# A change to a kernel

A Trainium2 kernel in raw Bass. Each change is traced through the code before it is run; then its result is given, and at the end why.

## The inputs

From the reference program:

~~~python
D_MODEL = 1024
BATCH = 1
SEQ = 1024
DEPTH = 2
N_MEM = 256
D_MAIN = D_MODEL
N_POOL_GROUPS = 4
POOL_WINDOWS = (2, 4, 8, 16)
POOL_GROUP = D_MAIN // N_POOL_GROUPS
FOX_HEADS = 16
FOX_HEAD_DIM = D_MAIN // FOX_HEADS
MEM_HEADS = 4
MEM_HEAD_DIM = 128
D_MEM = MEM_HEADS * MEM_HEAD_DIM
D_MIX = D_MAIN + D_MEM
D_IN = 2 * D_MIX
N_A = DEPTH // 2
N_B = DEPTH - N_A
Q_BLOCK = 128
ALPHA = (2 * DEPTH) ** 0.25
BETA = (8 * DEPTH) ** -0.25
LN_EPS = 1e-5
DEPTH_2 = 1
MIX_WIDTH = D_MODEL
GMLP_WIDTH = MIX_WIDTH // 2
RWKV_WIDTH = MIX_WIDTH - GMLP_WIDTH
HEAD_DIM = 64
GMLP_HEADS = GMLP_WIDTH // HEAD_DIM
RWKV_HEADS = RWKV_WIDTH // HEAD_DIM
CHUNK = 128
DECAY_LORA = 32
ICLR_LORA = 32
GATE_LORA = 96
RWKV_PROJ = 3 * RWKV_WIDTH + DECAY_LORA + ICLR_LORA + GATE_LORA
IN_WIDTH = 2 * GMLP_WIDTH + RWKV_PROJ
N_GROUPS = 4
EXPERTS_PER_GROUP = 8
N_EXPERTS = N_GROUPS * EXPERTS_PER_GROUP
TOP_K = 2
EXPERT_HIDDEN = 512
MOE_BLOCK = 128
RMS_EPS = 1e-6
GN_EPS = 64e-5
def setup_inputs(seed=0):
    out = dict(first_inputs(seed))
    for name, value in second_inputs(seed + 1).items():
        if name != "x":
            out[name + "_2"] = value
    return out
def setup_inputs(seed=0):
    import zlib
    import numpy as np
    out = dict(_drawn_inputs(seed))
    spreads = {}
    factors = {'mem': 2.888,
     'w_mem_kv': 2.747,
     'pool_scale': 3.359,
     'ada_b_2': 4.137,
     'norm1_g_2': 3.245,
     'gmlp_ln_w_2': 8.0,
     'gmlp_ln_b_2': 8.0,
     'gmlp_bs_2': 3.234,
     'rwkv_w2_2': 8.0,
     'rwkv_k_k_2': 21.809,
     'rwkv_k_a_2': 4.827,
     'rwkv_gn_w_2': 8.0,
     'rwkv_gn_b_2': 39.903,
     'norm2_g_2': 3.248,
     'router_group_b_2': 8.0,
     'router_expert_b_2': 25.15}
    for name, (base, spread) in spreads.items():
        noise = np.random.default_rng([zlib.crc32(name.encode()), seed]).standard_normal(out[name].shape)
        drawn = base * np.exp(spread * noise) if base else spread * noise
        out[name] = __import__('jax').numpy.asarray(drawn.astype(out[name].dtype))
    for name, factor in factors.items():
        out[name] = (out[name] * factor).astype(out[name].dtype)
    return out
~~~

## The kernel

This version passes the check below. Parts that the changes do not touch are left out, as marked.

~~~python
import math
from contextlib import ExitStack
import concourse.bass as bass
from concourse import mybir
F32 = mybir.dt.float32
F32R = mybir.dt.float32r
BF16 = mybir.dt.bfloat16
I32 = mybir.dt.int32
U32 = mybir.dt.uint32
ALU = mybir.AluOpType
ACT = mybir.ActivationFunctionType
X = mybir.AxisListType.X
P = 128
D = 1024
S = 1024
NT = S // P
ND = D // P
# ... lines 18 to 24 left out
N_MEM = 256
NM = N_MEM // P
# ... lines 27 to 37 left out
        self.banks, self.full, self.free = banks, full, free
        self.n, self.at = 0, {}
    def take(self, key):
        self.at[key] = self.n
        self.n += 1
        before = self.n - len(self.banks)
        return self.banks[self.at[key] % len(self.banks)], (before if before > 0 else None)
    def next(self):
        before = self.n + 1 - len(self.banks)
        return self.banks[self.n % len(self.banks)], (before if before > 0 else None)
    def nth(self, key):
        return self.at[key] + 1
# ... lines 50 to 53 left out
        self.sem, self.n = sem, 0
# ... lines 55 to 60 left out
        self.nc, self.ctx = nc, ctx
        self.of_stage = None
    def sem(self, name):
        if self.of_stage is None:
            return self.ctx.enter_context(self.nc.semaphore(name))
        self.of_stage.append(self.nc.alloc_semaphore(name=name))
        return self.of_stage[-1]
# ... lines 68 to 73 left out
    def sb(self, name, shape, dt=F32, ctx=None, **options):
        return (ctx or self.ctx).enter_context(self.nc.sbuf_tensor(name, shape, dt, **options))
# ... lines 76 to 79 left out
    bank, free = ring.next()
# ... lines 81 to 83 left out
class SplitX:
    def __init__(self, nc, E, name):
        self.nc, self.E = nc, E
        self.hi_set = E.sem(name + "_x_hi_set")
# ... lines 88 to 90 left out
    def rest(self, dve):
        E = self.E
        for d in range(ND):
            dve.wait_ge(self.hi_set, d + 1)
            self.nc.vector.tensor_tensor(E.x_lo[:, d, :], E.xT[:, d, :], E.x_hi[:, d, :].bitcast(F32), ALU.subtract)
class SplitProducts:
    def __init__(self, nc, E, name, st, used):
        self.nc, self.E, self.used = nc, E, used
        self.slots = [E.sb(f"{name}_{i}", [P, ND, P], ctx=st) for i in range(2)]
        self.landed = [E.sem(f"{name}_landed{i}") for i in range(2)]
        self.hi, self.lo = ([E.sb(f"{name}_{x}{i}", [P, ND, P], F32R, ctx=st) for i in range(2)] for x in ("hi", "lo"))
        self.hi_set, self.split = E.sem(name + "_hi_set"), E.sem(name + "_split")
        self.ahead = len(E.w0_hi)
    def load(self, sp, n, src):
        if n >= self.ahead + 2:
            sp.wait_ge(self.split, n - self.ahead - 1)
        sp.dma_start(self.slots[n % 2][:], src).then_inc(self.landed[n % 2], 16)
    def split_weights(self, pool, end):
        for n in range(self.ahead, end):
# ... lines 110 to 112 left out
            pool.wait_ge(self.landed[b], 16 * ((n - self.ahead) // 2 + 1))
            self.nc.gpsimd.tensor_copy(self.hi[b][:], self.slots[b][:]).then_inc(self.hi_set, 1)
            pool.wait_ge(self.hi_set, n - self.ahead + 1)
            self.nc.gpsimd.tensor_tensor(self.lo[b][:], self.slots[b][:], self.hi[b][:].bitcast(F32), ALU.subtract).then_inc(self.split, 1)
    def project(self, pe, bank, n, hf):
        E, cols = self.E, slice(hf * HALF, (hf + 1) * HALF)
# ... lines 119 to 128 left out
def stage_constants(nc, E, A):
    with ExitStack() as st:
        mem_rows = E.sb("mem_rows", [P, NM, D], ctx=st)
# ... lines 132 to 138 stand in the diff
        small_landed = E.sem("small_landed")
        const_set = E.sem("const_set")
        groups = [("mem", m, h) for m in range(NM) for h in range(2)]
        groups += [("x", t, h) for t in range(NT) for h in range(2)]
# ... lines 143 to 149 stand in the diff
                sp.dma_start(E.pool_scale[:], A["pool_scale_cols"]).then_inc(small_landed, 16)
# ... lines 151 to 156 left out
            def _(pool):
                nc.gpsimd.memset(E.ident[:], 0.0).then_inc(id_set, 1)
                nc.gpsimd.memset(E.causal[:], 0.0).then_inc(id_set, 1)
                pool.wait_ge(id_set, 2)
                nc.gpsimd.affine_select(out=E.ident[:], in_=E.ident[:], compare_op=ALU.not_equal, fill=1.0, base=0,
                                        pattern=[[-1, P]], channel_multiplier=1).then_inc(id_set, 1)
                nc.gpsimd.affine_select(out=E.causal[:], in_=E.causal[:], compare_op=ALU.is_ge, fill=MASKED, base=0,
                                        pattern=[[-1, P]], channel_multiplier=1).then_inc(id_set, 1)
                for g, w in enumerate(POOL_WINDOWS):
                    nc.gpsimd.iota(E.icount[:, g, :], pattern=[[1, PAD]], base=1, channel_multiplier=0,
                                   allow_small_or_imprecise_dtypes=True).then_inc(const_set, 1)
            @block.tensor
# ... lines 169 to 176 stand in the diff
                        pe.wait_ge(x_landed2, 16)
# ... lines 178 to 180 left out
                    rows = mem_rows if what == "mem" else x_rows
# ... lines 182 to 209 left out
def stage_memory_kv(nc, E, A):
    with ExitStack() as st:
        halves, landed = E.kv_w, E.kv_landed
        ring = Ring(E.banks, E.sem("mkv_full"), E.sem("mkv_free"))
        split = SplitX(nc, E, "kv")
        with nc.Block() as block:
# ... lines 216 to 247 left out
            def _(pool):
                hi_set = E.sem("w0_first_hi_set")
# ... lines 250 to 259 left out
        self.nc, self.E, self.ringA, self.ringD = nc, E, ringA, ringD
# ... lines 261 to 352 left out
        ringA = Ring(E.banks[0:4], E.sem("l0A_full"), E.sem("l0A_free"))
        ringD = Ring(E.banks[4:8], E.sem("l0D_full"), E.sem("l0D_free"))
# ... lines 355 to 488 left out
        self.nc, self.E, self.ring, self.rows_set, self.to, self.scale, self.shift = nc, E, ring, rows_set, to, scale, shift
        self.rows = [E.sb(f"{name}_rows{i}", [P, D], ctx=st) for i in range(2)]
# ... lines 491 to 526 left out
def stage_out(nc, E, A, layer, rows_in, rows_out, modulate=False, whole=NY):
# ... lines 528 to 552 left out
        ringD = Ring(E.banks[0:4], E.sem("outD_full" + n), E.sem("outD_free" + n))
        ringA = Ring(E.banks[4:8], E.sem("outA_full" + n), E.sem("outA_free" + n))
# ... lines 555 to 702 left out
class Forget:
    def __init__(self, nc, E, A, ring, room, st):
        self.nc, self.E, self.A, self.ring = nc, E, A, ring
# ... lines 706 to 709 left out
        self.landed, self.stored = E.sem("wf_landed"), E.sem("cum_stored")
# ... lines 711 to 724 left out
        nc, E = self.nc, self.E
# ... lines 726 to 734 left out
    def softplus(self, act):
        nc, e, of = self.nc, self.e, self.set
# ... lines 737 to 742 left out
    def biased(self, dve, link):
        V, ring, of = self.nc.vector, self.ring, self.set
# ... lines 745 to 751 left out
    def sums(self, dve, link):
        V, of = self.nc.vector, self.set
# ... lines 754 to 757 left out
def stage_fox(nc, E, A):
# ... lines 759 to 761 left out
    with ExitStack() as st:
        land = E.sb("w1_land", [P, ND, P], ctx=st)
        w_hi, w_lo = E.w1_hi, E.w1_lo
# ... lines 765 to 775 left out
        ident, causal = (E.sb(f"fox_{x}", [P, P], BF16, ctx=st) for x in ("ident", "causal"))
# ... lines 777 to 794 left out
        of_slot = {}
# ... lines 796 to 818 left out
        def values_of(n):
# ... lines 820 to 826 stand in the diff
                def project(k, d0, d1):
# ... lines 828 to 905 left out
            def _(sp):
                def load_w(m):
                    wait(sp, w_split, m - FIRST)
                    sp.dma_start(land[:], columns(*loads[m])).then_inc(w_landed, 16)
                def load_ncum(hd):
                    if hd >= 2:
                        sp.wait_ge(score_free, 2 * (NT * (hd // 2) - 1) + hd % 2 + 1)
# ... lines 913 to 920 stand in the diff
                        for j in range(2):
                            load_ncum(2 * loads[m][1] + j)
                wo_rows = A["w_out"][1].rearrange("(c p) n -> p c n", p=P)
# ... lines 924 to 932 stand in the diff
                nc.gpsimd.tensor_copy(causal[:], E.causal[:]).then_inc(mask_set, 1)
                for m in range(FIRST, len(loads)):
# ... lines 935 to 937 left out
                    nc.gpsimd.tensor_copy(w_hi[b][:], land[:]).then_inc(w_hi_set, 1)
                    pool.wait_ge(w_hi_set, m - FIRST + 1)
                    nc.gpsimd.tensor_tensor(w_lo[b][:], land[:], w_hi[b][:].bitcast(F32), ALU.subtract).then_inc(w_split, 1)
# ... lines 941 to 1055 left out
def stage_memory_and_gates(nc, E, A, layer):
    n = f"{layer}"
    with ExitStack() as st:
        NW = 4
        with ExitStack() as raw:
            w = E.w1 + [E.sb(f"wm_{i}", [P, ND, P], ctx=raw) for i in range(2, NW)]
        w_lo = E.w1_lo + [E.sb(f"wm_lo{i}", [P, ND, P], F32R, ctx=st) for i in range(2, NW)]
        w_hi = E.w1_hi
        landed = E.w1_landed + [E.sem(f"wm_landed{i}") for i in range(2, NW)]
        w_hi_set, w_split = E.sem("wm_hi_set"), E.sem("wm_split")
        qT = [E.sb(f"mem_qT{i}", [P, S], ctx=st) for i in range(2)]
        ringA = Ring(E.banks[0:4], E.sem("mA_full"), E.sem("mA_free"))
        ringD = Ring(E.banks[4:8], E.sem("mD_full"), E.sem("mD_free"))
        attn = MemoryAttention(nc, E, layer, ringA, ringD, st)
        mod = Modulation(nc, E, A, ringD, st)
# ... lines 1071 to 1250 left out
HD = 64
NPAIR = RW // P
C = 64
# ... lines 1254 to 1266 left out
        self.nc, self.E, self.A, self.ring = nc, E, A, ring
        self.w = [E.sb(f"ada_{i}", [P, self.HD_, HALF], ctx=st) for i in range(2)]
        self.landed = [E.sem(f"ada_landed{i}") for i in range(2)]
# ... lines 1270 to 1273 left out
        self.rows = [E.sb(f"gate_rows{i}", [P, HALF], ctx=st) for i in range(2)]
# ... lines 1275 to 1278 left out
        A, gain = self.A, self.gain
        for to, src in ((self.c_cols[:], A["c_2_cols"]), (self.b[:], A["ada_b_2_cols"]),
                        (gain[:, 0:ND], A["norm1_g_2_cols"]), (gain[:, ND:2 * ND], A["norm2_g_2_cols"])):
# ... lines 1282 to 1302 left out
        V, to = self.nc.vector, self.sum[g % self.SUMS][:]
# ... lines 1304 to 1321 left out
        nc, E, part = self.nc, self.E, self.sum[g % self.SUMS]
        bank, free = self.ring.take(("ada", g))
# ... lines 1324 to 1331 left out
    def take(self, dve, link, g):
        V, E, ring = self.nc.vector, self.E, self.ring
        dve.wait_ge(ring.full, ring.nth(("ada", g)))
        bank = ring.bank(("ada", g))
        if g in self.GATES:
            i, hf = self.GATES.index(g) // 2, g % 2
            dve.wait_ge(self.b_landed[hf], 16 * (i + 1))
            link(dve, V.tensor_tensor(self.rows[hf][:], bank[:], self.rows[hf][:], ALU.add))
            dve.sem_inc(ring.free, 1)
            dve.sem_inc(self.rows_set, 1)
        else:
            V.tensor_tensor(E.mod[:, 4 * g:4 * g + 4], bank[:, 0:4], self.b[:, 4 * g:4 * g + 4], ALU.add).then_inc(ring.free, 1)
    def gains(self, dve, link):
        V, E, ring = self.nc.vector, self.E, self.ring
# ... lines 1346 to 1349 left out
def stage_rwkv_pairs(nc, E, A):
    with ExitStack() as st:
        NW = 3
# ... lines 1353 to 1373 left out
        full = E.sb("m_full", [P, P], ctx=st)
# ... lines 1375 to 1379 left out
        W = NT * C
        abT, akT, rbT, rkT, Xm, XT, T1 = (E.sb(x, [P, 2, W], ctx=st) for x in ("abT", "akT", "rbT", "rkT", "Xm", "XT", "LX"))
        L = E.sb("L", [P, LEVELS, 2, W], ctx=st)
        aAV, GH = (E.sb(x, [P, 2, NT, 2 * HD], ctx=st) for x in ("aAV", "GH"))
# ... lines 1384 to 1386 left out
        ringA = Ring(E.banks[0:4], E.sem("rwA_full"), E.sem("rwA_free"))
        ringD = Ring(E.banks[4:8], E.sem("rwD_full"), E.sem("rwD_free"))
# ... lines 1389 to 1394 stand in the diff
        win = w_in[:, :, 2 * GW:]
        KIND = "rkv"
        fill = {("small", 0): 1, ("first", 0): 3}
        for c in range(NPAIR):
            fill |= {("X", c): 1, ("ak", c): 1, ("GH", c): 1, ("N", c): 1}
# ... lines 1400 to 1423 left out
        chunks = [(t, slice(q * C, (q + 1) * C)) for t in range(NT) for q in range(2)]
        of = lambda t: slice(t * C, (t + 1) * C)
        other = lambda rows: slice(C - rows.start, P - rows.start)
        with nc.Block() as block:
            @block.tensor
            def _(pe):
                def take(ring, key):
                    bank, free = ring.take(key)
# ... lines 1432 to 1437 stand in the diff
                            bank = take(ringA, ("lora", i, hf))
# ... lines 1439 to 1534 left out
                def tail(c):
# ... lines 1536 to 1546 left out
                    pe.wait_ge(ringA.free, ringA.nth(("GH", c, 1, 1)))
                    heads = [slice(j * HD, (j + 1) * HD) for j in range(2)]
                    halves = [slice(q * C, (q + 1) * C) for q in range(2)]
                    of_tiles = [(q, rows, j, o) for q, rows in enumerate(halves) for j, o in enumerate(heads)]
# ... lines 1551 to 1557 left out
                    for t in range(NT):
                        for q, rows, j, o in of_tiles:
                            nc.tensor.matmul(banks[q][o, of(t)], tok["b"][rows, t, o], GH[rows, j, t, HD:2 * HD], start=True, stop=False)
                        for q, rows, j, o in of_tiles:
                            last = nc.tensor.matmul(banks[q][o, of(t)], tok["k"][rows, t, o], tok["v"][rows, t, o], start=False, stop=True)
# ... lines 1563 to 1574 stand in the diff
                            for j in range(2):
                                cols = slice((t % UNITS) * P + j * HD, (t % UNITS) * P + (j + 1) * HD)
                                for rows in halves:
                                    nc.tensor.matmul(bank[rows, cols], rbT[rows, j, of(t)], GH[rows, j, t, HD:2 * HD], start=True, stop=False)
# ... lines 1579 to 1584 stand in the diff
                for name, *args in script:
# ... lines 1586 to 1588 left out
            def _(sp):
# ... lines 1590 to 1618 left out
                        load(m)
# ... lines 1620 to 1625 stand in the diff
                def tail(c):
                    fill_("GH", c)
                    fill_("N", c)
                    sp.wait_ge(ringD.free, ringD.nth(("Q", c, 1)))
                    sp.wait_ge(ringA.free, ringA.nth(("Yi", c, 1)))
# ... lines 1631 to 1636 stand in the diff
                load_uv(0)
# ... lines 1638 to 1656 left out
                for name, *args in script:
                    if name in steps:
                        steps[name](*args)
                    if name == "fill" and args[0] == "level" and args[1] == NPAIR - 1:
# ... lines 1661 to 1666 stand in the diff
            @block.gpsimd
# ... lines 1668 to 1720 left out
            def _(act):
                def got(key):
# ... lines 1723 to 1728 stand in the diff
                            if i > 0 and hf == 0:
# ... lines 1730 to 1939 left out
                        V.tensor_tensor(chunk(QTs, q), u3(ringD.bank(("Q", c, q))), chunk(r[c % 2][:], q), ALU.add).then_inc(ringD.free, 1)
# ... lines 1941 to 1951 left out
EXPERTS = N_GROUPS * PER_GROUP
TOP_K = 2
EH = 512
ASSIGNED = S * TOP_K
OVER = (ASSIGNED - 1) // P
BLOCKS = EXPERTS + OVER
LOOPED = EXPERTS + 1
def stage_mix(nc, E, A, rows_in, rows_out, normed_out):
    H = GW // HD
    NR = N_GROUPS + EXPERTS
    with ExitStack() as st:
        sb = lambda name, shape, dt=F32: E.sb(name, shape, dt, ctx=st)
# ... lines 1964 to 1971 left out
        STREAMS = ("n", "mt", "uv", "qt", "yi", "v")
        stream = {x: [sb(f"s_{x}{i}", [P, 2 * GW if x == "uv" else 512]) for i in range(2)] for x in STREAMS}
        landed = {x: [E.sem(f"s_{x}_landed{i}") for i in range(2)] for x in STREAMS}
# ... lines 1975 to 1993 left out
        ringA = Ring(E.banks[0:2], E.sem("mixA_full"), E.sem("mixA_free"))
        ringO = Ring(E.banks[2:4], E.sem("mixO_full"), E.sem("mixO_free"))
        ringD = Ring(E.banks[4:8], E.sem("mixD_full"), E.sem("mixD_free"))
# ... lines 1997 to 2003 left out
        with nc.Block() as block:
            @block.tensor
            def _(pe):
                def take(ring, key):
                    bank, free = ring.take(key)
                    wait(pe, ring.free, free)
                    return bank
# ... lines 2011 to 2146 left out
                    sp.wait_ge(sems["rows"], t + 1)
# ... lines 2148 to 2179 left out
            def _(pool):
                pool.wait_ge(w_landed["ws"], 16)
                nc.gpsimd.affine_select(out=ws[:], in_=ws[:], compare_op=ALU.is_ge, fill=0.0, base=0,
                                        pattern=[[0, H], [-1, P]], channel_multiplier=1).then_inc(sems["tril"], 1)
            @block.scalar
            def _(act):
                def got(key):
                    act.wait_ge(ringA.full, ringA.nth(key))
                    return ringA.bank(key)
# ... lines 2189 to 2232 left out
            def _(dve):
# ... lines 2234 to 2238 left out
                def got(key):
                    dve.wait_ge(ringD.full, ringD.nth(key))
                    return ringD.bank(key)
# ... lines 2242 to 2329 left out
                        ins.then_inc(sems["rows"], 1)
# ... lines 2331 to 2344 left out
                for t in range(NT + 5):
# ... lines 2346 to 2367 left out
                    if 5 <= t:
                        V.tensor_tensor(E.logits[:, t - 5, :], got(("r", t - 5))[:, 0:NR], E.rb[:], ALU.add).then_inc(ringD.free, 1)
# ... lines 2370 to 2374 left out
UP_PIECES, DOWN_PIECES = ("g0", "g1", "u0", "u1"), ("d0", "d1")
PIECES = UP_PIECES + DOWN_PIECES
SPLIT_PIECES = ("g0", "g1", "u0", "u1", "d0", "d1")
def stage_experts(nc, E, A, normed, x_rows):
    NR = N_GROUPS + EXPERTS
    with ExitStack() as st:
        sb = lambda name, shape, dt=F32: E.sb(name, shape, dt, ctx=st)
# ... lines 2382 to 2390 left out
        ovexp = sb("ovexp", [P, OVER + 1])
        iota_j = sb("iota_j", [P, P])
        before = sb("before", [P, P])
        token_id = sb("token_id", [P, NT])
        slot, part_i, block_i = (sb(x, [P, NT], I32) for x in ("slot", "part_i", "block_i"))
# ... lines 2396 to 2408 stand in the diff
        x_hi, x_lo = [sb("e_x_hi0", [P, ND, P], F32R), odd[1]], [sb("e_x_lo0", [P, ND, P], F32R), odd[2]]
# ... lines 2410 to 2420 left out
        R = {x: E.sem("route_" + x) for x in ("consts", "gsub", "gexp", "ssub", "sexp", "both", "ranks", "places", "table", "idx", "over", "masks", "at_weight", "of_slot", "xm0", "xh0", "xl0", "xm1")}
        two = lambda name: [E.sem(f"{name}{i}") for i in range(2)]
        xg_in, y_out = (two(x) for x in ("xg_landed", "y_stored"))
        landed, hi_set, lo_set = ({x: E.sem(f"{n}_{x}") for x in SPLIT_PIECES} for n in ("landed", "hi_set", "lo_set"))
# ... lines 2425 to 2427 left out
        O = {x: E.sem("over_" + x) for x in steps + ("hi_set", "lo_set", "xg_landed", "y_stored", "through")}
        gate_b, up_b, xT_b, hT_b, down_b, rank_b = E.banks[0], E.banks[1], E.banks[2:4], E.banks[4], E.banks[5:7], E.banks[7]
# ... lines 2430 to 2433 left out
        def piece_of(x, e):
            n = (NHC if x[0] == "d" else ND) // 2
            half = int(x[1])
            return views[x[0]][bass.ds(e, 1), :, half * n:(half + 1) * n, :].rearrange("o p c n -> p (o c) n")
        def chunks(ap, x):
# ... lines 2439 to 2444 stand in the diff
        def blocks_in_turn(eng, step):
# ... lines 2446 to 2452 left out
        def blocks_filled(eng):
            eng.wait_ge(R["over"], 1)
            return eng.value_load(n_over[0:1, 0:1], min_val=0, max_val=OVER)
        def further_blocks(eng, filled, begin, step, end=None):
# ... lines 2457 to 2462 left out
        with nc.Block() as block:
            @block.sync
            def _(sp):
                first_over = []
                def expert(b):
                    if isinstance(b, int) and b == EXPERTS:
                        if not first_over:
                            sp.wait_ge(R["over"], 1)
                            first_over.append(sp.value_load(ovexp_i[0:1, 0:1], min_val=0, max_val=EXPERTS - 1))
# ... lines 2472 to 2479 stand in the diff
                sp.wait_ge(xg_in[0], 16)
                for x in UP_PIECES:
# ... lines 2482 to 2484 left out
                def step(b, s):
                    last = isinstance(b, int) and b + 2 >= LOOPED
                    if not last:
                        for x in UP_PIECES:
                            load(x, b + 2)
                    if not (isinstance(b, int) and b + 1 >= LOOPED):
# ... lines 2491 to 2497 stand in the diff
                    e = sp.value_load(ovexp_i[0:1, bass.ds(j + 1, 1)], min_val=0, max_val=EXPERTS - 1)
                    for x in SPLIT_PIECES:
                        sp.dma_start(chunks(land[x][:], x), piece_of(x, e)).then_inc(landed[x], 16)
                blocks_in_turn(sp, step)
# ... lines 2502 to 2508 stand in the diff
# ... lines 2509 to 2516 left out
            def _(pe):
# ... lines 2518 to 2525 left out
                nc.tensor.matmul(rank_b[:, 0:NT * EXPERTS], before_r, flat, start=True, stop=True).then_inc(R["ranks"], 1)
# ... lines 2527 to 2603 left out
                def down_of(b):
                    pe.wait_ge(M["h_lo_set"], b + 1)
                    need(pe, M["y_set"], b)
                    down(M["down_full"], lambda x: pe.wait_ge(lo_set[x], b + 1), lambda x: kept_in(x, b))
                blocks_in_turn(pe, step)
                filled = blocks_filled(pe)
# ... lines 2610 to 2612 left out
                def further(j):
                    split = lambda x: pe.wait_ge(O["lo_set"], j * len(SPLIT_PIECES) + SPLIT_PIECES.index(x) + 1)
# ... lines 2615 to 2627 left out
                further_blocks(pe, filled, lambda: pe.wait_ge(M["y_set"], LOOPED), further)
            @block.gpsimd
            def _(pool):
                own = E.sem("route_pool")
                nc.gpsimd.iota(iota_j[:], pattern=[[1, P]], base=0, channel_multiplier=0,
                               allow_small_or_imprecise_dtypes=True).then_inc(R["consts"], 1)
                nc.gpsimd.memset(before[:], 0.0).then_inc(own, 1)
                pool.wait_ge(own, 1)
                nc.gpsimd.affine_select(out=before[:], in_=before[:], compare_op=ALU.is_gt, fill=-1.0, base=0,
# ... lines 2637 to 2649 stand in the diff
                    pool.wait_ge(M["y_set"], b + 1)
# ... lines 2651 to 2653 left out
                for b in range(LOOPED):
                    if b >= 2:
                        pool.wait_ge(M["xT_full"], 2 * (b - 1))
# ... lines 2657 to 2667 stand in the diff
                        if j >= 1:
                            pool.wait_ge(O["xT_full"], 2 * j)
                        gather(xg[0][:], LOOPED + j).then_inc(O["xg_landed"], 16)
                        pool.wait_ge(O["y_set"], j + 1)
                        add(LOOPED + j, yb[0]).then_inc(O["y_stored"], 16)
                        pool.wait_ge(O["y_stored"], 16 * (j + 1))
            @block.scalar
            def _(act):
# ... lines 2676 to 2683 left out
                def hi(x, b):
                    if kept_in(x, b) != x:
                        act.wait_ge(M["gate_full"], LOOPED)
                    elif x in free:
                        need(act, free[x], b)
                    elif isinstance(b, int) and b == 0:
# ... lines 2690 to 2697 stand in the diff
                for x in UP_PIECES:
# ... lines 2699 to 2733 left out
                blocks_in_turn(act, step)
# ... lines 2735 to 2741 stand in the diff
                    act.wait_ge(O["gate_full"], j + 1)
# ... lines 2743 to 2745 left out
                further_blocks(act, filled, lambda: act.wait_ge(M["down_full"], 2 * LOOPED), further)
            @block.vector
            def _(dve):
# ... lines 2749 to 2754 left out
                each = lambda ap, n: ap.rearrange("p (t o) -> p t o", o=1).broadcast_to([P, NT, n])
# ... lines 2756 to 2762 stand in the diff
                    link(dve, V.scalar_tensor_tensor(marks, marks, float(n), over_t(iota_j[:, 0:n], n), ALU.mult, ALU.add))
                    link(dve, V.tensor_reduce(first[:], marks, X, ALU.min))
                    link(dve, V.tensor_tensor(one, over_t(iota_j[:, 0:n], n), each(first[:], n), ALU.is_equal))
                link(dve, V.tensor_reduce(best[:], gl, X, ALU.max))
                V.tensor_tensor(gexp[:], gl, each(best[:], N_GROUPS), ALU.subtract).then_inc(R["gsub"], 1)
# ... lines 2768 to 2775 left out
                V.tensor_tensor(sexp[:], sel[:], each(best[:], PER_GROUP), ALU.subtract).then_inc(R["ssub"], 1)
# ... lines 2777 to 2804 left out
                for k, (one32, expert) in enumerate(((one32a, expert1), (one32b, expert2))):
# ... lines 2806 to 2813 left out
                    link(dve, V.tensor_tensor(at_block[k][:], over_t(iota_j[:, 0:TABLE], TABLE), each(block_f[k][:], TABLE), ALU.is_equal))
                    link(dve, V.tensor_tensor(at_block[k][:], at_block[k][:].bitcast(F32), each(token_id[:], TABLE), ALU.mult))
                    for h in range(2):
# ... lines 2817 to 2827 stand in the diff
                    link(dve, V.tensor_tensor(gprob[:], top0[:], den[:], ALU.mult))
# ... lines 2829 to 2841 left out
                def lo_x(m, b, s):
                    dve.wait_ge(m["x_hi_set"], b + 1)
                    V.tensor_tensor(x_lo[s][:], xm[s][:], x_hi[s][:].bitcast(F32), ALU.subtract).then_inc(m["x_lo_set"], 1)
                def lo_h(m, b):
                    dve.wait_ge(m["h_hi_set"], b + 1)
                    V.tensor_tensor(h_lo[:], hT_b.rearrange("p (c n) -> p c n", n=P), h_hi[:].bitcast(F32), ALU.subtract).then_inc(m["h_lo_set"], 1)
                def results(m, b, s):
# ... lines 2849 to 2854 left out
                    V.scalar_tensor_tensor(yb[s][:], down_rows, of_slot[:, of_block], gate[:], ALU.mult, ALU.mult).then_inc(m["y_set"], 1)
# ... lines 2856 to 2860 left out
                V.tensor_tensor(x_lo[0][:, 0:4, :], xm[0][:, 0:4, :], x_hi[0][:, 0:4, :].bitcast(F32), ALU.subtract).then_inc(R["xl0"], 1)
                dve.wait_ge(M["x_hi_set"], 1)
                V.tensor_tensor(x_lo[0][:, 4:8, :], xm[0][:, 4:8, :], x_hi[0][:, 4:8, :].bitcast(F32), ALU.subtract).then_inc(M["x_lo_set"], 1)
# ... lines 2864 to 2878 left out
                    V.tensor_copy(n_over[:], upto[:, EXPERTS - 1:EXPERTS]).then_inc(R["over"], 1)
# ... lines 2880 to 2912 left out
                filled = blocks_filled(dve)
# ... lines 2914 to 2917 left out
                        V.tensor_tensor(w_lo[x][:], land[x][:], w_hi[x][:].bitcast(F32), ALU.subtract).then_inc(O["lo_set"], 1)
# ... lines 2919 to 2932 left out
        sb = lambda name, shape, dt=F32: E.sb(name, shape, dt, ctx=st)
# ... lines 2934 to 2967 left out
def build_program(nc, A):
    with ExitStack() as ctx:
        E = Env(nc, ctx)
        E.psum = ctx.enter_context(nc.psum_tensor("psum", [P, 8 * HALF], F32))
        E.banks = [E.psum[:, i * HALF:(i + 1) * HALF] for i in range(8)]
        E.dve_chain = E.sem("dve_chain")
        E.chain_n = 0
        E.kv_landed = [E.sem(f"mkv_landed{i}") for i in range(2)]
        E.out_stored = E.sem("out_stored")
        E.w0_landed = [E.sem(f"w0_first_landed{i}") for i in range(2)]
        E.wo_first_landed = [E.sem(f"wo_first_landed{i}") for i in range(2)]
        E.wo1_landed = [E.sem(f"wo1_ahead_landed{i}") for i in range(6)]
        E.w_lora_landed = E.sem("w_lora_ahead_landed")
        E.cx_landed = [E.sem(f"cx_landed{t}") for t in range(NT)]
        E.gain_landed = E.sem("final_gain_landed")
        E.mix_ahead = {x: E.sem("mix_ahead_" + x) for x in ("o", "ws", "ln", "small")}
        E.w1_landed = [E.sem(f"w1_landed{i}") for i in range(2)]
        E.ncum_rows = nc.dram_tensor("ncum_rows", (FOX_HEADS, S), F32, kind="Internal").ap()
# ... lines 2986 to 2990 left out
        E.ident = E.sb("ident", [P, P])
        E.ones = E.sb("ones", [P, P])
        E.eps_ln = E.sb("eps_ln", [P, 1])
        E.eps_rms = E.sb("eps_rms", [P, 1])
        E.eps_gn = E.sb("eps_gn", [P, 1])
        E.mod = E.sb("mod", [P, 6 * ND])
        E.mod_rows = E.sb("mod_rows", [P, 2 * ND])
        E.mod_dram = nc.dram_tensor("mod_by_row", (2, D), F32, kind="Internal").ap()
        E.causal = E.sb("causal", [P, P])
        E.icount = E.sb("icount", [P, len(POOL_WINDOWS), PAD])
        E.pool_scale = E.sb("pool_scale", [P, ND])
        E.b_forget = E.sb("b_forget_col", [FOX_HEADS, 1])
        E.gates = nc.dram_tensor("gate_rows_dram", (P, 2 * D), F32, kind="Internal").ap()
        E.v_dram, E.yi_dram = (nc.dram_tensor(x, (P, NT, RW), F32, kind="Internal").ap() for x in ("v_rows", "yi_rows"))
# ... lines 3005 to 3100 left out
~~~

## The check

Each version is built for the chip and then run in the instruction-level simulator with its race detector on. The run must end, and the outputs must be finite and agree with the reference within bounds. A version can fail by a data race, a semaphore race, a deadlock, NaN or inf, wrong values, a read of memory that it has not written, or a refusal by the build. The simulator fills memory that was never written with NaN and refuses most reads of bytes that still belong to an earlier tile.

## Change 1, to the kernel above

~~~diff
--- before.py
+++ after.py
@@ -132,7 +132,7 @@
         x_rows = E.sb("x_rows", [P, NT, D], ctx=st)
         x_landed = E.sem("x_landed")
         x_landed2 = E.sem("x_landed2")
-        mem_landed = E.sem("mem_landed")
+        mem_landed = [E.sem(f"mem_landed{m}") for m in range(NM)]
         id_set = E.sem("id_set")
         turned = Ring(E.banks[0:4], E.sem("turn_full"), E.sem("turn_free"))
         turned2 = Ring(E.banks[4:8], E.sem("turn2_full"), E.sem("turn2_free"))
@@ -143,7 +143,8 @@
         with nc.Block() as block:
             @block.sync
             def _(sp):
-                sp.dma_start(mem_rows[:], A["mem"].rearrange("o (m p) d -> p (o m) d", p=P)).then_inc(mem_landed, 16)
+                for m in range(NM):
+                    sp.dma_start(mem_rows[:, m, :], A["mem"][0, m * P:(m + 1) * P, :]).then_inc(mem_landed[m], 16)
                 xv = A["x"].rearrange("o (t p) d -> p (o t) d", p=P)
                 sp.dma_start(x_rows[:, 0:4, :], xv[:, 0:4, :]).then_inc(x_landed, 16)
                 sp.dma_start(x_rows[:, 4:8, :], xv[:, 4:8, :]).then_inc(x_landed2, 16)
@@ -169,8 +170,8 @@
             def _(pe):
                 pe.wait_ge(id_set, 4)
                 for n, (what, t, h) in enumerate(groups):
-                    if what == "mem" and n == 0:
-                        pe.wait_ge(mem_landed, 16)
+                    if what == "mem" and h == 0:
+                        pe.wait_ge(mem_landed[t], 16)
                     if what == "x" and h == 0 and t == 0:
                         pe.wait_ge(x_landed, 16)
                     if what == "x" and h == 0 and t == 4:
@@ -820,7 +821,6 @@
             if n % 2 or n == 0:
                 return None
             return (n - 1) // NT, ((n - 1) % NT) // 2
-        mod_moved = E.sem("mod_rows_moved")
         with nc.Block() as block:
             @block.tensor
             def _(pe):
@@ -913,8 +913,6 @@
                     sp.dma_start(ncum[hd % 2][:], E.ncum_rows[hd:hd + 1, :].broadcast_to([P, S])).then_inc(ncum_landed[hd % 2], 16)
                 for j in range(2):
                     load_ncum(j)
-                sp.dma_start(E.mod_dram.rearrange("i (k p) -> p i k", p=P), E.mod[:, 3 * ND:5 * ND].rearrange("p (i k) -> p i k", i=2),
-                             allow_slow_non_contiguous=True).then_inc(mod_moved, 16)
                 for m in range(FIRST, len(loads)):
                     load_w(m)
                     if loads[m] == ("v", loads[m][1]) and loads[m][1] > 0:
@@ -924,9 +922,6 @@
                 sp.wait_ge(ringP.full, ringP.nth(tuple(pieces[-1][:3])))
                 for i in range(6):
                     sp.dma_start(E.wo1[:, 2 * i:2 * i + 2, :], wo_rows[:, 2 * i:2 * i + 2, :]).then_inc(E.wo1_landed[i], 16)
-                sp.wait_ge(mod_moved, 16)
-                sp.dma_start(E.mod_rows[:].rearrange("p (i k) -> p i k", i=2), E.mod_dram.rearrange("i (p k) -> p i k", p=P)).then_inc(mod_moved, 16)
-                sp.wait_ge(mod_moved, 32)
             @block.gpsimd
             def _(pool):
                 nc.gpsimd.tensor_copy(ident[:], E.ident[:]).then_inc(mask_set, 1)
@@ -1389,6 +1384,7 @@
         w_uv = E.sb("w_uv", [P, ND, UVW], ctx=st)
         uv_rows = [E.sb(f"uv_rows{i}", [P, UVW], ctx=st) for i in range(2)]
         router_landed = E.sem("router_landed")
+        modT, modT_set, mod_moved = E.sb("modT", [2 * ND, P], ctx=st), E.sem("modT_set"), E.sem("mod_rows_moved")
         uv_landed, uv_stored = E.sem("w_uv_landed"), [E.sem(f"uv_stored{i}") for i in range(2)]
         S_ = {x: E.sem("rw_" + x) for x in ("shift", "sq", "cc", "front", "level", "exp1", "exp2", "exp3", "lora", "stored", "tanh", "rstore", "ab")}
         w_in = A["w_in_2"][0].rearrange("(c p) n -> p c n", p=P)
@@ -1432,6 +1428,8 @@
                     wait(pe, ring.free, free)
                     return bank
                 def lora():
+                    bank = take(ringA, ("mod",))
+                    nc.tensor.transpose(bank[0:2 * ND, 0:P], E.mod[:, 3 * ND:5 * ND], E.ident[:]).then_inc(ringA.full, 1)
                     pe.wait_ge(E.w_lora_landed, 16)
                     for i, (lo, n) in enumerate(LORAS):
                         for hf in range(NH):
@@ -1563,12 +1561,6 @@
                             if t == NT - 1 and j == 1:
                                 last.then_inc(ringD.full, 1)
                     fill_("N", c)
-                    banks = [take(ringD, ("Q", c, q)) for q in range(2)]
-                    for t in range(NT):
-                        for q, rows, j, o in of_tiles:
-                            last = nc.tensor.matmul(banks[q][o, of(t)], GH[rows, j, t, 0:HD], rbT[rows, j, of(t)], start=True, stop=True)
-                            if t == NT - 1 and j == 1:
-                                last.then_inc(ringD.full, 1)
                     for th in range(2):
                         bank = take(ringA, ("Yi", c, th))
                         for t in range(UNITS * th, UNITS * (th + 1)):
@@ -1579,6 +1571,12 @@
                                 for rows in halves:
                                     last = nc.tensor.matmul(bank[rows, cols], rkT[rows, j, of(t)], tok["v"][rows, t, heads[j]], start=False, stop=True)
                         last.then_inc(ringA.full, 1)
+                    banks = [take(ringD, ("Q", c, q)) for q in range(2)]
+                    for t in range(NT):
+                        for q, rows, j, o in of_tiles:
+                            last = nc.tensor.matmul(banks[q][o, of(t)], GH[rows, j, t, 0:HD], rbT[rows, j, of(t)], start=True, stop=True)
+                            if t == NT - 1 and j == 1:
+                                last.then_inc(ringD.full, 1)
                     fill_("Yi", c)
                 steps = {"lora": lora, "proj": proj, "small": small_, "sums": sums, "turn": turn, "A": a_part, "AV": av, "level": level, "tail": tail,
                          "fill": fill_}
@@ -1620,6 +1618,9 @@
                 def turn(c):
                     sp.wait_ge(ringA.free, ringA.nth(("tv", c, 1)))
                     sp.dma_start(E.v_dram[:, :, c * P:(c + 1) * P], tok["v"][:]).then_inc(S_["rstore"], 16)
+                    if c == 0:
+                        sp.wait_ge(ringA.free, ringA.nth(("mod",)))
+                        sp.dma_start(E.mod_dram.rearrange("i (k p) -> (i k) p", p=P), modT[:]).then_inc(mod_moved, 16)
                 def a_part(c):
                     for name in ("ab", "X", "ak", "rb", "rk"):
                         fill_(name, c)
@@ -1631,6 +1632,9 @@
                     for to, src in ((E.mt_dram, MTs), (E.n_dram, Ns), (E.qt_dram, QTs)):
                         sp.dma_start(to[:, c * S:(c + 1) * S], src).then_inc(S_["stored"], 16)
                     sp.dma_start(E.yi_dram[:, :, c * P:(c + 1) * P], Yi).then_inc(S_["stored"], 16)
+                    if c == 0:
+                        sp.wait_ge(mod_moved, 16)
+                        sp.dma_start(E.mod_rows[:].rearrange("p (i k) -> p i k", i=2), E.mod_dram.rearrange("i (p k) -> p i k", p=P)).then_inc(mod_moved, 16)
                     fill_("Yi", c)
                 for m in range(NW):
                     load(m)
@@ -1661,6 +1665,7 @@
                         ahead(args[2])
                 sp.wait_ge(S_["stored"], 64 * NPAIR)
                 sp.wait_ge(router_landed, 64)
+                sp.wait_ge(mod_moved, 32)
                 for i in range(2):
                     sp.wait_ge(uv_stored[i], 16 * (len(units) // 2))
                 sp.wait_ge(S_["rstore"], 16 * NPAIR)
@@ -1723,6 +1728,7 @@
                     act.wait_ge(ringA.full, ringA.nth(key))
                     return ringA.bank(key)
                 def lora():
+                    nc.scalar.copy(modT[:], got(("mod",))[0:2 * ND, 0:P]).then_inc(ringA.free, 1)
                     for i, (_, n) in enumerate(LORAS):
                         for hf in range(NH):
                             bank = got(("lora", i, hf))
@@ -2396,13 +2402,13 @@
         part, block_f = sb("part", [P, NT]), [sb(f"block_f{k}", [P, NT]) for k in range(TOP_K)]
         weight = [sb(f"weight{k}", [P, NT]) for k in range(TOP_K)]
         weight_hi, weight_lo = ([sb(f"weight_{x}{k}", [P, NT], F32R) for k in range(TOP_K)] for x in ("hi", "lo"))
-        unfilled, of_slot = sb("unfilled", [P, BLOCKS]), sb("of_slot", [P, BLOCKS])
+        of_slot = sb("of_slot", [P, BLOCKS])
         TABLE = BLOCKS + BLOCKS % 2
         at_block = [sb(f"at_block{k}", [P, NT, TABLE], F32R) for k in range(TOP_K)]
         PIECE = ND * EH // 2
         odd = [sb("xg1", [P, D]), sb("e_x_hi1", [P, ND, P], F32R), sb("e_x_lo1", [P, ND, P], F32R)]
         land = {x: sb("land_" + x, [P, PIECE]) for x in SPLIT_PIECES}
-        idx, row = (sb(x, [P, BLOCKS], I32) for x in ("idx", "row"))
+        row = sb("row", [P, BLOCKS], I32)
         ovexp_i, n_over = sb("ovexp_i", [P, OVER + 1], I32), sb("n_over", [P, 1], I32)
         w_hi, w_lo = ({x: sb(f"{h}_{x}", [P, PIECE], F32R) for x in SPLIT_PIECES} for h in ("hi", "lo"))
         xg, xm = [sb("xg0", [P, D]), odd[0]], [sb("e_xm", [P, ND, P])] * 2
@@ -2439,6 +2445,10 @@
             return ap.rearrange("p (c n) -> p c n", n=D if x[0] == "d" else EH)
         def kept_in(x, b):
             return "g" + x[1] if x[0] == "d" and isinstance(b, int) and b == LOOPED - 1 else x
+        last_landed = {x: E.sem(f"last_landed_{x}") for x in DOWN_PIECES}
+        blocks_of = lambda x: LOOPED - (x in DOWN_PIECES)
+        def landed_of(x, b):
+            return (landed[x], b * 16 + 16) if kept_in(x, b) == x else (last_landed[x], 16)
         def need(eng, sem, value):
             if not isinstance(value, int) or value > 0:
                 eng.wait_ge(sem, value)
@@ -2472,8 +2482,11 @@
                         return first_over[0]
                     return b
                 def load(x, b):
-                    need(sp, lo_set[x], b)
-                    sp.dma_start(chunks(land[x][:], x), piece_of(x, expert(b))).then_inc(landed[x], 16)
+                    if kept_in(x, b) != x:
+                        sp.wait_ge(lo_set[kept_in(x, b)], LOOPED)
+                    else:
+                        need(sp, lo_set[x], b)
+                    sp.dma_start(chunks(land[kept_in(x, b)][:], x), piece_of(x, expert(b))).then_inc(landed_of(x, b)[0], 16)
                 for x in SPLIT_PIECES:
                     load(x, 0)
                 sp.dma_start(gate[:], E.gates[:, D:2 * D]).then_inc(gate_landed, 16)
@@ -2491,7 +2504,7 @@
                         for x in DOWN_PIECES:
                             load(x, b + 1)
                     if isinstance(b, int) and b + 1 == LOOPED:
-                        for x in UP_PIECES:
+                        for x in SPLIT_PIECES:
                             sp.wait_ge(lo_set[x], LOOPED)
                         gain_ahead()
                 def load_further(j):
@@ -2502,7 +2515,7 @@
                 filled = blocks_filled(sp)
                 def begin():
                     for x in SPLIT_PIECES:
-                        sp.wait_ge(landed[x], 16 * LOOPED)
+                        sp.wait_ge(landed[x], 16 * blocks_of(x))
                         sp.wait_ge(lo_set[x], LOOPED)
                     sp.wait_ge(E.gain_landed, 16)
                 def further(j):
@@ -2637,13 +2650,17 @@
                                         pattern=[[1, P]], channel_multiplier=-1).then_inc(R["consts"], 1)
                 nc.gpsimd.iota(e128[:], pattern=[[P, EXPERTS]], base=0, channel_multiplier=0,
                                allow_small_or_imprecise_dtypes=True).then_inc(own, 1)
-                nc.gpsimd.iota(token_id[:], pattern=[[P, NT]], base=1, channel_multiplier=1,
+                nc.gpsimd.iota(token_id[:], pattern=[[P, NT]], base=-2 * S, channel_multiplier=1,
                                allow_small_or_imprecise_dtypes=True).then_inc(own, 1)
                 nc.gpsimd.memset(keep, 1.0).then_inc(own, 1)
                 pool.wait_ge(own, 4)
                 nc.gpsimd.memset(keep.rearrange("p (e t) -> p e t", t=NT)[:, :, 0:1], 0.0).then_inc(R["consts"], 1)
+                nc.gpsimd.memset(xg[0][:], 0.0).then_inc(own, 1)
+                nc.gpsimd.memset(xg[1][:], 0.0).then_inc(own, 1)
+                pool.wait_ge(own, 6)
                 pool.wait_ge(R["idx"], 1)
-                gather = lambda to, b: nc.gpsimd.indirect_dma_start(to, None, normed[:, :], bass.IndirectOffsetOnAxis(ap=idx[:, b:b + 1], axis=0))
+                gather = lambda to, b: nc.gpsimd.indirect_dma_start(to, None, normed[:, :], bass.IndirectOffsetOnAxis(ap=row[:, b:b + 1], axis=0),
+                                                                   bounds_check=S - 1, oob_is_err=False)
                 add = lambda b, y: nc.gpsimd.indirect_dma_start(x_rows[:, :], bass.IndirectOffsetOnAxis(ap=row[:, b:b + 1], axis=0), y[:], None,
                                                                 bounds_check=S - 1, oob_is_err=False, compute_op=ALU.add)
                 def add_block(b):
@@ -2657,11 +2674,11 @@
                     gather(xg[b % 2][:], b).then_inc(xg_in[b % 2], 16)
                     if b >= 4:
                         add_block(b - 4)
+                pool.wait_ge(R["over"], 1)
+                filled = pool.value_load(n_over[0:1, 0:1], min_val=0, max_val=OVER)
                 for b in range(LOOPED - 4, LOOPED):
                     add_block(b)
                 pool.wait_ge(y_out[0], 16 * (EXPERTS // 2 + 1))
-                pool.wait_ge(R["over"], 1)
-                filled = pool.value_load(n_over[0:1, 0:1], min_val=0, max_val=OVER)
                 with pool.If(filled > 1):
                     pool.wait_ge(M["xT_full"], 2 * LOOPED)
                     for j in range(OVER - 1):
@@ -2690,8 +2707,8 @@
                         act.wait_ge(R["of_slot"], 1)
                     else:
                         need(act, M["down_full"], b * 2)
-                    act.wait_ge(landed[x], b * 16 + 16)
-                    nc.scalar.copy(w_hi[kept_in(x, b)][:], land[x][:]).then_inc(hi_set[x], 1)
+                    act.wait_ge(*landed_of(x, b))
+                    nc.scalar.copy(w_hi[kept_in(x, b)][:], land[kept_in(x, b)][:]).then_inc(hi_set[x], 1)
                 def hi_x(b, s):
                     act.wait_ge(M["xm_set"], b + 1)
                     nc.scalar.copy(x_hi[s][:], xm[s][:]).then_inc(M["x_hi_set"], 1)
@@ -2735,7 +2752,7 @@
                 filled = blocks_filled(act)
                 def further(j):
                     for n, x in enumerate(SPLIT_PIECES):
-                        act.wait_ge(landed[x], j * 16 + 16 * (LOOPED + 1))
+                        act.wait_ge(landed[x], j * 16 + 16 * (blocks_of(x) + 1))
                         nc.scalar.copy(w_hi[x][:], land[x][:]).then_inc(O["hi_set"], 1)
                     act.wait_ge(O["xm_set"], j + 1)
                     nc.scalar.copy(x_hi[0][:], xm[0][:]).then_inc(O["x_hi_set"], 1)
@@ -2756,7 +2773,7 @@
                 over_t = lambda ap, n: ap.rearrange("p (o n) -> p o n", o=1).broadcast_to([P, NT, n])
                 def lo(x, b):
                     dve.wait_ge(hi_set[x], b + 1)
-                    V.tensor_tensor(w_lo[kept_in(x, b)][:], land[x][:], w_hi[kept_in(x, b)][:].bitcast(F32), ALU.subtract).then_inc(lo_set[x], 1)
+                    V.tensor_tensor(w_lo[kept_in(x, b)][:], land[kept_in(x, b)][:], w_hi[kept_in(x, b)][:].bitcast(F32), ALU.subtract).then_inc(lo_set[x], 1)
                 def first_max(values, marks, one, n, top, first):
                     link(dve, V.tensor_reduce(top[:], values, X, ALU.max))
                     link(dve, V.tensor_tensor(marks, values, each(top[:], n), ALU.is_lt))
@@ -2817,11 +2834,9 @@
                         four = slice(h * NT // 2, (h + 1) * NT // 2)
                         V.tensor_tensor(at_part[k][:, four, :], over_t(iota_j[:], P)[:, four, :], each(part[:], P)[:, four, :], ALU.is_equal).then_inc(R["places"], 1)
                 dve.wait_ge(R["table"], 1)
-                V.tensor_scalar(idx[:], rank_b[:, 0:BLOCKS], -1.0, 0.0, ALU.add, ALU.max).then_inc(R["idx"], 1)
+                V.tensor_scalar(row[:], rank_b[:, 0:BLOCKS], float(2 * S), None, ALU.add).then_inc(R["idx"], 1)
                 lo("g0", 0)
                 lo("g1", 0)
-                link(dve, V.tensor_scalar(unfilled[:], rank_b[:, 0:BLOCKS], 0.0, float(4 * S), ALU.is_equal, ALU.mult))
-                link(dve, V.scalar_tensor_tensor(row[:], rank_b[:, 0:BLOCKS], -1.0, unfilled[:], ALU.add, ALU.add))
                 def weights():
                     link(dve, V.tensor_reduce(den[:], gexp[:], X, ALU.add))
                     link(dve, V.reciprocal(den[:], den[:]))
~~~

### Trace

1. Hunks in diff order.
 - `mem_landed` becomes two semaphores; the single load of `mem_rows` becomes one DMA per `m`; PE waits per `m`.
 - `stage_fox` loses `mod_moved`, the `E.mod` to `E.mod_dram` store and the `E.mod_rows` load.
 - `stage_rwkv_pairs` gains `modT` [16, 128] F32, `modT_set`, `mod_moved`, a `ringA` slot `("mod",)`, an ACT copy, and both DMAs in `turn(0)` and `tail(0)`.
 - PE `tail` issues Yi before Q.
 - `stage_experts` drops `unfilled` and `idx`; `row` serves gather and add; `token_id` starts at -2048; both `xg` buffers are cleared.
 - Block 32's `d0`/`d1` land in `land["g0"]`/`land["g1"]`, signalled by `last_landed`.
 - Pool reads `n_over` before its last four adds.

2. `mem` loads. For m=0 and 1, `A["mem"][0, m*P:(m+1)*P, :]` is [128, 1024], into `mem_rows[:, m, :]`, also [128, 1024]. `groups` begins (mem,0,0), (mem,0,1), (mem,1,0), (mem,1,1). PE waits `mem_landed[0]` at n=0 and `mem_landed[1]` at n=2, each for 16 from exactly one DMA. Each semaphore has one transfer, so partial completions cannot mix, which is the hazard the Trainium skill describes in DMA: Bandwidth & Descriptors. Closed by `pe.wait_ge(mem_landed[t], 16)`.

3. The modulation transpose: shape and index. `E.mod[:, 3*ND:5*ND]` is [128, 16]; with the 128-wide `E.ident` the output is [16, 128] in `bank[0:16, 0:128]`, F32, within one bank. Row i*8+k, column p holds `E.mod[p, 24+8i+k]`. The store sends it to `"i (k p) -> (i k) p"`, so element (i, k*128+p) receives it. The removed store used `"i (k p) -> p i k"`, the same placement. The reload view is unchanged. Values agree.

4. Is `E.mod` written by then? The removed DMA in `stage_fox` read the same columns without a wait on their writer, at an earlier stage, so their writer lies before it. `Modulation.take` writes gates to `self.rows`, not `E.mod`; columns 24 to 39 are groups 6 to 9. The order of stage calls is left out. Readers of `mod_rows` between the old and new load would lie in left-out lines; no printed line reads it there.

5. `ringA` counts with the new slot. PE takes `("mod",)` before the `("lora", i, hf)` keys; ACT's `lora` copies mod before its lora loop. Both orders match, and `nth` values are computed from `take`, so each later key shifts by one for producer and consumer alike. The PE block is traced before sp and ACT, so `at[("mod",)]` exists. The mod transpose increments `full` once, the copy increments `free` once. `modT_set` is never used and harmless.

6. The DMA pair. In `turn(0)` sp waits `ringA.free` at mod's nth, so `modT` is complete, then stores (+16). In `tail(0)` it waits 16, then reloads `mod_rows` (+16), and the stage ends on `sp.wait_ge(mod_moved, 32)`. The DRAM read after write is ordered by a full-count wait, as the skill demands. `modT` costs 512 bytes per partition; the stage's total cannot be formed from printed lines.

7. Yi before Q. Could the next pair overwrite `GH` or `rbT` while Q still reads them? Previously Yi was the last reader, so a guard on Yi would now be short. `GH` is filled through the `("GH", ...)` keys and `rbT` through `"rb"`, both evacuations of PE products; such a next-pair product is issued after `tail(c)` in PE order if single buffers are to work, and the skill's TensorE page says matmuls start and complete in program order. A full signal of one of these keys for pair c+1 therefore implies Q of c has finished. The evacuation lines are left out, so this rests on the keys. Ring order: `ringD` still sees N then Q, `ringA` GH then Yi; `fill_("N")` stays before both and `fill_("Yi")` after both. No crossing of either ring's order arises. sp waits both `Q` and `Yi` frees before storing.

8. `row` arithmetic. token_id = t*128 + p - 2048, from -2048 to -1025. A filled slot sums one term, giving row 0..1023; an empty slot gives 0 + 2048 = 2048, above `S - 1`, dropped. `at_block` is F32R: 1025..2047 need eleven significant bits, 2048 one. The Trainium skill does not give F32R's width; the old largest values needed ten. The hi/lo splits elsewhere show that F32R is narrower than F32, but nothing printed rounds at eleven bits. `tensor_scalar` reads PSUM F32 and writes SBUF I32 on VectorE, which is legal. Whether another use of `token_id` or of a positive `at_block` exists is left out.

9. Gather with skipped rows. Rows not fetched keep the old `xg` bytes. For b=0 and b=1 those are the zeros from the memsets; for b=2 on, finite rows of block b-2. Their results go to the add, whose `row` 2048 is dropped by the same bound. `own` counts: `before` 1, `e128`, `token_id`, `keep` 4, memsets 6, matching `pool.wait_ge(own, 6)` before any gather; PE is ordered through `xg_in`. DVE writes `row` and increments `R["idx"]`, and pool waits that. The removed later write of `row` leaves no second writer.

10. Does clearing `xg[1]` touch routing scratch? `xg[1]` is `odd[0]`; `keep`, `flat` and `at_part` are views whose definitions are left out. The gather formerly wrote it only after `R["idx"]`; the memset comes earlier. No printed line puts a routing view on `odd[0]`, so this remains an unseen risk.

11. Last block's down pieces. sp at b=31: `last` is true, so only `load("d0", 32)` and `load("d1", 32)`: wait `lo_set["g0"] >= 33`, then DMA to `land["g0"]`. Splitting block 32's `g0` needs its load, issued at b=30, not the new load, so no cycle. ACT `hi("d0", 32)` waits `gate_full >= 33`, `last_landed["d0"] >= 16`, copies `land["g0"]`, increments `hi_set["d0"]` to 33; DVE `lo` reads the same buffer and brings `lo_set["d0"]` to 33. A middle trip, b=10: `landed["d0"] >= 176`, the old path. Register-valued b takes `kept_in == x`; `expert` already requires the final 32 to be a plain integer.

12. Counts afterwards. `landed["d0"]` ends at 16*32 = 512; `begin` waits 16*32; `further` waits 16*33 + 16j. For `g0`: 528, then 544 + 16j. `begin` waits `lo_set` of all six at 33, covering the reads of `land["g0"]` by d0. `gain_ahead` now waits all six as well. Shape: 2048 elements as [P, 2, 1024].

13. Pool's earlier wait on `R["over"]`. sp needs it at b=30, before `load(d, 31)`; hence `results(31)` already depends on it. At the new point pool has issued adds 0..28, enough for results up to 30 with two `yb` slots. `over` cannot depend on adds 30 and later without an older deadlock. The wait likely closes.

14. Weighing. No printed line yields a fault. The riskiest new access is the gather leaving `xg` rows untouched, closed by the two memsets with `pool.wait_ge(own, 6)`. Among the unseen points are views on `odd[0]` and uses of `at_block`'s sign. The forecast is that the version passes.

Verdict before the run: it passes the check (chance of passing: 75 in 100).

### Result

The version passed the check. It also gave the right result on a Trainium2 chip.

## Why change 1 passed

A near version failed with a semaphore race:

~~~text
SemaphoreRace: Activation (I-24071) waits for semaphore $156 landed_d0 >= 512, which can be met by SP (I-21987) (incremented it to 512) and also by SP (I-21991) (incremented it to 528): on hardware the wait may pass after either.
~~~

From that version to this one:

~~~diff
--- before.py
+++ after.py
@@ -2446,4 +2446,8 @@
         def kept_in(x, b):
             return "g" + x[1] if x[0] == "d" and isinstance(b, int) and b == LOOPED - 1 else x
+        last_landed = {x: E.sem(f"last_landed_{x}") for x in DOWN_PIECES}
+        blocks_of = lambda x: LOOPED - (x in DOWN_PIECES)
+        def landed_of(x, b):
+            return (landed[x], b * 16 + 16) if kept_in(x, b) == x else (last_landed[x], 16)
         def need(eng, sem, value):
             if not isinstance(value, int) or value > 0:
@@ -2483,5 +2487,5 @@
                     else:
                         need(sp, lo_set[x], b)
-                    sp.dma_start(chunks(land[kept_in(x, b)][:], x), piece_of(x, expert(b))).then_inc(landed[x], 16)
+                    sp.dma_start(chunks(land[kept_in(x, b)][:], x), piece_of(x, expert(b))).then_inc(landed_of(x, b)[0], 16)
                 for x in SPLIT_PIECES:
                     load(x, 0)
@@ -2501,5 +2505,5 @@
                             load(x, b + 1)
                     if isinstance(b, int) and b + 1 == LOOPED:
-                        for x in UP_PIECES:
+                        for x in SPLIT_PIECES:
                             sp.wait_ge(lo_set[x], LOOPED)
                         gain_ahead()
@@ -2512,5 +2516,5 @@
                 def begin():
                     for x in SPLIT_PIECES:
-                        sp.wait_ge(landed[x], 16 * LOOPED)
+                        sp.wait_ge(landed[x], 16 * blocks_of(x))
                         sp.wait_ge(lo_set[x], LOOPED)
                     sp.wait_ge(E.gain_landed, 16)
@@ -2704,5 +2708,5 @@
                     else:
                         need(act, M["down_full"], b * 2)
-                    act.wait_ge(landed[x], b * 16 + 16)
+                    act.wait_ge(*landed_of(x, b))
                     nc.scalar.copy(w_hi[kept_in(x, b)][:], land[kept_in(x, b)][:]).then_inc(hi_set[x], 1)
                 def hi_x(b, s):
@@ -2749,5 +2753,5 @@
                 def further(j):
                     for n, x in enumerate(SPLIT_PIECES):
-                        act.wait_ge(landed[x], j * 16 + 16 * (LOOPED + 1))
+                        act.wait_ge(landed[x], j * 16 + 16 * (blocks_of(x) + 1))
                         nc.scalar.copy(w_hi[x][:], land[x][:]).then_inc(O["hi_set"], 1)
                     act.wait_ge(O["xm_set"], j + 1)
~~~

The delicate place is the load of `d0` and `d1` for block 32. For earlier blocks, `need(sp, lo_set[x], b)` holds the next load until the previous block's piece is split, so ACT's wait on `landed[x]` has already passed. Block 32's load waits instead on `lo_set[kept_in(x, b)]`, the split of `g0` or `g1`, which says nothing about block 31's `d0`.

The near version still sent block 32's increment to `landed[x]`. Its message names the result: ACT's wait for 512 (block 31: 31*16 + 16) could be met by the SP DMA that reached 512 and by the one that reached 528. The kernel before the change was protected by `need(sp, lo_set["d0"], 32)`, in effect.

Here `landed_of(x, b)` sends block 32 to `last_landed[x]`, and ACT reads it by `act.wait_ge(*landed_of(x, b))`. `landed["d0"]` then ends the looped part at 512, and `blocks_of` gives 512 in `begin` and 528 + 16j in `further`. The later loads follow `lo_set[x] >= LOOPED`.

The deciding rule is the message's: a wait must not be met by an increment that it did not count and that is ordered neither after the wait nor after the increments that it counted. The Trainium skill's DMA page agrees: when two DMAs in flight share a semaphore, a wait for the first can pass before it has landed.

The trace in hindsight. The forecast was right. Steps 11 and 12 decided it: they follow block 32 to `last_landed` and recount 512, 528 and 528 + 16j correctly. Neither asks why `last_landed` must exist: `lo_set["g0"]` does not order ACT's wait for 512 on `landed["d0"]`.

Steps 4, 7 and 10 rested on left-out lines (stage order, `GH` and `rbT` evacuations, views on `odd[0]`). The simulator run reported no fault at those places. Step 8's F32R doubt is settled for this run by agreeing values, in the simulator and on the chip.

To carry over. When a DMA load is moved to another buffer and its guard is replaced by that buffer's guard, check whether the old guard also kept two loads from being in flight on one semaphore; if so, the moved load must be ordered after the earlier wait or after the increments that it counts, or the earlier wait must count the moved load's increment too, or the moved load needs its own semaphore and every later count recomputed.
